# A change to a kernel

A Trainium2 kernel in Tile. Each change is traced through the code before it is run; then its result is given, and at the end why.

## The inputs

From the reference program:

~~~python
D_MODEL = 1024
BATCH = 1
SEQ = 512
DEPTH = 2
HEAD_DIM = 64
N_SB_HEADS = 4
N_MOBA_HEADS = 4
N_MLA_HEADS = 4
N_NSA_HEADS = 4
N_MEM_HEADS = 4
MEM_LEN = 256
BRANCH_W = 4 * HEAD_DIM
N_BRANCHES = 5
Q_BLOCK = 128
MOBA_BLOCK = 256
MOBA_TOPK = 3
MLA_Q_RANK = 256
MLA_KV_RANK = 128
MLA_NOPE = 64
MLA_ROPE = 32
MLA_V = 64
ROPE_THETA = 10000.0
NSA_CMP_LEN = 32
NSA_CMP_STRIDE = 16
NSA_SEL_LEN = 64
NSA_TOPN = 16
NSA_WINDOW = 512
NSA_PHI_HIDDEN = 128
N_GROUPS = 4
EXPERTS_PER_GROUP = 4
N_EXPERTS = N_GROUPS * EXPERTS_PER_GROUP
D_EXPERT = 256
TOPK_IN_GROUP = 2
DEEPNORM_ALPHA = (2.0 * DEPTH) ** 0.25
DEEPNORM_BETA = (8.0 * DEPTH) ** -0.25
LN_EPS = 1e-5
RMS_EPS = 1e-6
NEG = -1e30
BIG = 1e30
IN_TOTAL = sum(IN_SIZES)
IN_SPLITS = tuple(int(c) for c in np.cumsum(IN_SIZES)[:-1])
kernel_name = 'hybrid_gated_sparse_mixers_hmoe'
~~~

The reference program's inputs, by name, type and shape:

~~~text
x: float32 [1, 512, 1024]
mem: float32 [1, 256, 1024]
w_in: float32 [2, 1024, 2860]
g_cq: float32 [2, 256]
g_ckv: float32 [2, 128]
w_uq: float32 [2, 256, 384]
w_ukv: float32 [2, 128, 512]
nsa_pe: float32 [2, 32, 64]
w_phi_k1: float32 [2, 2048, 128]
w_phi_k2: float32 [2, 128, 64]
w_phi_v1: float32 [2, 2048, 128]
w_phi_v2: float32 [2, 128, 64]
w_mem_kv: float32 [2, 1024, 512]
w_br: float32 [2, 5, 256, 1024]
w_gate: float32 [2, 5, 1024, 1024]
b_gate: float32 [2, 5, 1024]
w_out: float32 [2, 1024, 1024]
ln1_g: float32 [2, 1024]
ln1_b: float32 [2, 1024]
w_rg: float32 [2, 1024, 4]
b_rg: float32 [2, 4]
w_re: float32 [2, 4, 1024, 4]
b_re: float32 [2, 4, 4]
w_up: float32 [2, 16, 1024, 512]
w_down: float32 [2, 16, 256, 1024]
ln2_g: float32 [2, 1024]
ln2_b: float32 [2, 1024]
~~~

## The kernel

This version passes the check below. Parts that the changes do not touch are left out, as marked.

~~~python
import math
from contextlib import ExitStack
import numpy as np
import concourse.bass as bass
import concourse.tile as tile
from concourse import mybir
F32 = mybir.dt.float32
F32R = mybir.dt.float32r
BF16 = mybir.dt.bfloat16
I32 = mybir.dt.int32
U32 = mybir.dt.uint32
AF = mybir.ActivationFunctionType
ALU = mybir.AluOpType
AX = mybir.AxisListType
P = 128
D = 1024
S = 512
NT = 4
KT = 8
DEPTH = 2
MEM = 256
ALPHA = (2.0 * DEPTH) ** 0.25
LN_EPS = 1e-5
RMS_EPS = 1e-6
NCMP = 31
BIGN = 1e33
CAP = 112
NE = 16
DE = 256
SLOPES = [2.0 ** (-2.0 * (h + 1)) for h in range(4)]
def host_constants():
# ... lines 32 to 42 left out
    half = 16
# ... lines 44 to 58 left out
    v[:, 24:28] = SLOPES
    v[:, 28:30] = q[:, None] + CAP * np.arange(NE - 2, NE) - 65536.0
    c["vec"] = v
    c["iota"] = np.tile(np.arange(CAP, dtype=np.float32), (P, 1))
    return c
class Trunk:
    def __init__(self, tc, A, C, out, dbg=None, upto=None):
        self.tc, self.nc, self.A, self.C, self.out = tc, tc.nc, A, C, out
        self.dbg, self.upto = dbg or {}, upto
        self.uid = 0
    def nm(self, s):
        self.uid += 1
        return f"{s}_{self.uid}"
    def dump(self, name, ap):
        if name in self.dbg:
            self.nc.sync.dma_start(self.dbg[name], ap)
    def sb(self, pool, shape, tag, dt=F32):
        return pool.tile(shape, dt, tag=tag, name=self.nm(tag))
    def ps(self, tag, shape=(P, 512)):
        return self.pp[tag].tile(list(shape), F32, tag=tag, name=self.nm(tag))
    def hi(self, out, in_, scale=None, eng="act"):
        nc = self.nc
        if eng == "act":
            if scale is None:
                nc.scalar.copy(out, in_)
            elif isinstance(scale, float):
                nc.scalar.activation(out, in_, AF.Copy, scale=scale)
            else:
                nc.scalar.activation(out, in_, AF.Copy, scale=scale)
        else:
            if scale is None:
                nc.vector.tensor_copy(out, in_)
            else:
                nc.vector.tensor_scalar(out, in_, scale, None, ALU.mult)
    def lo(self, out, in_, hi, scale=None, eng="dve"):
        nc = self.nc
        e = nc.vector if eng == "dve" else nc.gpsimd
        if scale is None:
            return e.tensor_tensor(out, in_, hi.bitcast(F32), ALU.subtract)
        return e.scalar_tensor_tensor(out, in_, scale, hi.bitcast(F32), ALU.mult, ALU.subtract)
    def mm(self, out, lhsT, rhs, start, stop):
        self.nc.tensor.matmul(out, lhsT, rhs, start=start, stop=stop)
    def mm3(self, out, ah, al, bh, bl, start, stop):
        self.mm(out, ah, bh, start, False)
        self.mm(out, ah, bl, False, False)
        self.mm(out, al, bh, False, stop)
    def tr(self, out, in_, k=P):
        self.nc.tensor.transpose(out, in_, self.ident[:k, :k])
    def load_w(self, src, shape, tag="rw", pool=None):
        t = self.sb(pool or self.wp, [P, 1024 if tag == "rw" else 256], tag)
        n = 1
        for x in shape:
            n *= x
        v = t[:, :n]
        if len(shape) == 2:
            v = v.rearrange("p (a b) -> p a b", a=shape[0])
        if src is not None:
            self.nc.sync.dma_start(v, src)
        return v
    def split_w(self, raw, tag="wh", eng="dve", pool=None):
        a, b = raw.shape[1:]
        n = a * b if tag == "bh" else 1024
        t = self.sb(pool or self.wp, [P, 2, n], tag, F32R)
        h, l = (t[:, i, : a * b].rearrange("p (a b) -> p a b", a=a) for i in range(2))
        self.hi(h, raw)
        self.lo(l, raw, h, eng=eng)
        return h, l
    def cols(self, w, c0, n):
        return w[:, c0 : c0 + n].rearrange("(k p) c -> p k c", p=P)
    def fm_tile(self, wh, wl, M=P, N=S, x=None, cut=1):
        o = self.ps("f")
        xh, xl = (self.xh, self.xl) if x is None else x
        for c in range(cut):
            n = slice(c * N // cut, (c + 1) * N // cut)
            for k in range(KT):
                for m, (a, b) in enumerate(((wh, xh), (wh, xl), (wl, xh))):
                    self.nc.tensor.matmul(o[:M, n], a[:, k, :M], b[:, k, n], start=c + k + m == 0, stop=k == KT - 1 and m == 2,
                                          skip_group_check=cut > 1)
        return o
    def fm_chunk(self, w, c0, use, n=2, cut=1):
        for j in range(n):
            h, l = self.split_w(self.load_w(self.cols(w, c0 + j * P, P), (KT, P)))
            use(j, self.fm_tile(h, l, cut=cut))
            yield
# ... lines 143 to 146 left out
        def part(g, kk, t):
            if g not in hl:
                hl[g] = self.split_w(self.load_w(w[512 * g : 512 * g + 512, c0 : c0 + 256].rearrange("(k p) c -> p k c", p=P), (4, 256)))
            h, l = hl[g]
            k = 4 * g + kk
            sl = slice(t * P, (t + 1) * P)
            d = o[t // 2][:, 256 * (t % 2) : 256 * (t % 2) + 256]
            for m, (a, b) in enumerate(((xh, h), (xh, l), (xl, h))):
                self.nc.tensor.matmul(d, a[:, k, sl], b[:, kk, :], start=k == 0 and m == 0 and t % 2 == 0,
                                      stop=k == KT - 1 and m == 2, skip_group_check=True)
        its = [(g, kk) for g in range(2) for kk in range(4)]
# ... lines 158 to 167 left out
    H2 = (slice(0, 64), slice(64, 128))
    def q_stack(self, ps, rows, scale):
        q = self.sb(self.ap, [P, S], "qk", F32R)
        other = self.H2[rows.start == 0]
        self.hi(q[rows, :], ps[rows, :S], scale)
        self.lo(q[other, :], ps[rows, :S], q[rows, :], scale)
        return q
    def k_pair(self, ps, n=S):
        kh = [self.sb(self.ap, [P, S], "qk", F32R) for _ in range(2)]
        kl = self.sb(self.ap, [P, S], "qk", F32R)
        for r, k in zip(self.H2, kh):
            other = self.H2[r.start == 0]
            self.hi(k[r, :n], ps[r, :n])
            self.hi(k[other, :n], ps[r, :n])
            self.lo(kl[r, :n], ps[r, :n], k[r, :n])
        return [(kh[0], kl, self.H2[0]), (kh[1], kl, self.H2[1])]
    def v_split(self, ps, nh=4):
        v = self.sb(self.ap, [P, nh, P], "v", F32R)
        src = ps[:, : nh * 64].rearrange("p (h d) -> p h d", d=64)
        self.hi(v[:, :, 0:64], src)
        self.lo(v[:, :, 64:128], src, v[:, :, 0:64])
        return v
    def score_block(self, i, L, passes, strip, slope=1.0, gate=None, causal=False):
# ... lines 191 to 204 left out
        else:
            nc.vector.tensor_reduce(mn, s[:, :L], AX.X, ALU.min)
            src = s[:, :L]
        nc.scalar.activation(e[:, :L], src, AF.Exp, bias=mn, scale=-1.0, accum_out=st[:, 1:2])
        nc.vector.reciprocal(st[:, 2:3], st[:, 1:2])
        if gate is None:
# ... lines 211 to 214 left out
    def to_pt(self, e, nb, dst):
        t = self.ps("pt")
        for b in range(nb):
            self.tr(t[:, b * P : (b + 1) * P], e[:, b * P : (b + 1) * P])
        src = t[:, : nb * P].rearrange("p (b q) -> p b q", q=P)
        h, l = dst
        self.hi(h, src)
        self.lo(l, src, h)
    def pv_out(self, pv, o32, at):
        tmp = self.sb(self.ap, [P, S], "ot")
        self.nc.scalar.copy(tmp[0:64, :], pv[64:128, :S])
        self.nc.vector.tensor_tensor(o32[at, :], pv[0:64, :S], tmp[0:64, :], ALU.add)
    def o_split(self, o32):
        o = self.sb(self.gp, [P, 2, S], "oh", F32R)
        h, l = o[:, 0, :], o[:, 1, :]
        self.hi(h, o32)
        self.lo(l, o32, h)
        return h, l
    def o_tile(self):
        return self.sb(self.gp, [P, S], "oo")
    def pt_tiles(self):
        h = self.sb(self.ap, [P, 13 * P], "pth", F32R)
        l = self.sb(self.ap, [P, 13 * P], "ptl", F32R)
        return h, l
    def causal_dst(self, pt, i, rev=False):
        out = []
        for t in pt:
            v = t.rearrange("p (c q) -> p c q", q=P)
            a = v[:, i : i + 3 * i + 1 : 3, :]
            out.append(a)
        return out
    def causal_pv(self, pv, pt, vt, start, stop):
        for j in range(NT):
            n = S - P * j
            c0 = (j + 3 * j) * P
            for m, t in enumerate(pt):
                self.mm(pv[:, P * j : S], vt(j), t[:, c0 : c0 + n], start and j == 0 and m == 0, stop and j == NT - 1 and m == 1)
    def causal_head(self, passes, vt, strip=0, slope=1.0):
        pt = self.pt_tiles()
        for i in range(NT):
            L = P * (i + 1)
            e = self.score_block(i, L, passes, self.strip[:, 384 - P * i : 512] if strip == 0 else None, slope, causal=strip == 1)
            self.to_pt(e, i + 1, self.causal_dst(pt, i))
        pv = self.ps("pv")
        self.causal_pv(pv, pt, vt, True, True)
        return pv
    def std_passes(self, q, k, qr=None):
        kh, kl, r = k
        return [(lambda sl: q[:, sl], lambda sl: kh[:, sl]), (lambda sl: q[r, sl], lambda sl: kl[r, sl])]
    def mem_kv(self, l):
        A = self.A
# ... lines 266 to 289 left out
        def __init__(self, tiles):
            self.tiles = tiles
        def __getitem__(self, at):
            return self.tiles[at[1]][:, at[2]]
    def mem_q(self, l, cut=1):
        self.mq = []
        def use(j, ps):
            for r in self.H2:
                self.mq.append(self.q_stack(ps, r, -0.125))
        yield from self.fm_chunk(self.A["w_in"][l], 2604, use, cut=cut)
# ... lines 300 to 317 left out
    def sb_v(self, l, outer="k"):
        self.sv = []
        yield from self.tm_chunk(self.A["w_in"][l], 512, lambda t, ps: self.sv.append(self.v_split(ps)), outer=outer)
# ... lines 321 to 323 left out
        def useq(j, ps):
            for r in self.H2:
                self.sq.append(self.q_stack(ps, r, 0.125))
        def usek(j, ps):
            self.sk += self.k_pair(ps)
# ... lines 329 to 334 left out
    def sb_att(self, l, out):
        nc = self.nc
        for pr in range(2):
            o32 = self.o_tile()
            out.append(o32)
            for hh in range(2):
# ... lines 341 to 343 left out
                for i in range(NT):
                    L = P * (i + 1)
# ... lines 346 to 350 left out
                    t = self.sb(self.ap, [P, 516], "ne")
                    nc.scalar.activation(t[:, :L], s[:, :L], AF.Tanh, scale=0.5)
                    nc.vector.tensor_scalar(t[:, :L], t[:, :L], -0.5, 0.5, ALU.mult, ALU.add)
                    u = self.sb(self.ap, [P, 516], "ne")
                    nc.vector.memset(u[:, L : L + 1], 1.0)
                    nc.vector.tensor_tensor_scan(u[:, :L][:, ::-1], t[:, :L][:, ::-1], self.zeros.to_broadcast([P, L]), 1.0, ALU.mult, ALU.add)
                    nc.vector.tensor_tensor(t[:, :L], u[:, 1 : L + 1], u[:, :L], ALU.subtract)
                    self.to_pt(t, i + 1, self.causal_dst(pt, i))
# ... lines 359 to 366 left out
        def useq(j, ps):
            for r in self.H2:
                self.bq.append(self.q_stack(ps, r, -0.125 / SLOPES[len(self.bq)]))
        def usek(j, ps):
            self.bk += self.k_pair(ps)
# ... lines 372 to 380 left out
    def moba_att(self, l, out):
        for pr in range(2):
            o32 = self.o_tile()
            out.append(o32)
            for hh in range(2):
                h = 2 * pr + hh
                q, k = self.bq[h], self.bk[h]
                pv = self.causal_head(self.std_passes(q, k), lambda j: self.bv[j][:, h, :], 0, SLOPES[h])
                self.pv_out(pv, o32, self.H2[hh])
                yield
            self.dump(f"o_moba{pr}_{l}", o32)
    def mla_qkv(self, l):
        nc, A = self.nc, self.A
        w = A["w_in"][l]
        SC = -(96.0 ** -0.5)
        self.lq, self.lk, self.lv = [], [], []
        cq, sq, cc = {}, {}, {}
        for j, c0 in ((2, 1792), (0, 1536), (1, 1664)):
            h, lw = self.split_w(self.load_w(self.cols(w, c0, P), (KT, P)))
            p = self.fm_tile(h, lw)
            cq[j] = self.sb(self.ap, [P, S], "mt")
            nc.scalar.copy(cq[j], p)
            sq[j] = self.sb(self.ap, [P, 516], "ne")
            nc.scalar.activation(sq[j][:, :S], p, AF.Square)
# ... lines 405 to 418 left out
        u = self.sb(self.wp, [P, 2, 1024], "wh", F32R)
# ... lines 420 to 445 left out
        def normed(c, js):
            rb = self.ps("s")
            for t in range(NT):
                self.tr(rb[:, t * P : (t + 1) * P], rk[:, c + 2 * t : c + 2 * t + 1].to_broadcast([P, P]))
            for j in js:
                x, g = cq[j], self.pcol[:, 40 + j : 41 + j]
                nc.vector.tensor_tensor(x, x, rb, ALU.mult)
                cc[j] = self.sb(self.ap, [P, 2, S], "cp", F32R)
                self.hi(cc[j][:, 0, :], x, g)
                self.lo(cc[j][:, 1, :], x, cc[j][:, 0, :], g)
# ... lines 456 to 511 left out
    def mla_att(self, l, out):
        for pr in range(2):
            o32 = self.o_tile()
            out.append(o32)
            for hh in range(2):
                h = 2 * pr + hh
                (qa, qb), (ka, kb) = self.lq[h], self.lk[h]
                K = slice(0, 96)
# ... lines 520 to 527 left out
        nc, A = self.nc, self.A
        w = A["w_in"][l]
        pe = self.sb(self.ap, [P, 2, 2, 64], "kt")
# ... lines 531 to 537 left out
        def tile_of(c0, c1):
            raw = self.load_w(None, (KT, P))
            nc.sync.dma_start(raw[:, :, 0:64], self.cols(w, 2208 + c0, 64))
            nc.sync.dma_start(raw[:, :, 64:128], self.cols(w, 2208 + c1, 64))
            return self.fm_tile(*self.split_w(raw))
# ... lines 543 to 574 left out
        w2 = self.sb(self.ap, [P, 2, 64], "kt")
# ... lines 576 to 614 left out
        def useq(j, ps):
            for r in self.H2:
                self.nq.append(self.q_stack(ps, r, -0.125 / SLOPES[len(self.nq)]))
# ... lines 618 to 620 left out
    def nsa_att(self, l, out):
# ... lines 622 to 652 left out
        for pr in range(2):
# ... lines 654 to 673 left out
            self.dump(f"o_nsa{pr}_{l}", o32)
    def gates(self, l, b, o, first):
        nc, A = self.nc, self.A
        if first:
# ... lines 678 to 697 left out
    def setup(self):
        nc, C = self.nc, self.C
        cp = self.cp
        def ld(name, shape, src=None, tag=None):
            t = cp.tile(shape, F32, tag=tag or name, name=tag or name)
            nc.sync.dma_start(t, C[name] if src is None else src)
            return t
        self.ident = ld("mats", [P, P], C["mats"][:, 0, :], "ident")
        self.zeros = cp.tile([P, 1], F32, tag="zeros", name="zeros")
        nc.vector.memset(self.zeros, 0.0)
        self.ones = cp.tile([P, 2], F32, tag="ones", name="ones")
        nc.vector.memset(self.ones, 1.0)
        self.mhalf = cp.tile([P, 16], F32, tag="mhalf", name="mhalf")
        nc.vector.memset(self.mhalf, -0.5)
        self.onesb = cp.tile([P, P], BF16, tag="onesb", name="onesb")
        nc.vector.memset(self.onesb, 1.0)
        self.trib = cp.tile([P, P], BF16, tag="trib", name="trib")
        self.gate = cp.tile([P, NT, 12], F32, tag="gate", name="gate")
        self.ld = ld
    def setup_rest(self):
        C, ld = self.C, self.ld
        self.mask = ld("mask", [P, P + 1])
        self.strip = ld("strip", [P, S])
        self.vec = ld("vec", [P, 48])
        self.prio = self.vec[:, 32:48]
        self.cstrip = ld("cstrip", [P, NT, 32])
        self.rope = ld("rope", [P, S])
        tri = self.sb(self.base, [P, P], "mg")
        self.nc.sync.dma_start(tri, C["mats"][:, 1, :])
        self.nc.vector.tensor_copy(self.trib, tri)
    def layer_cols(self, l):
        nc, A = self.nc, self.A
# ... lines 730 to 735 left out
        ps = self.ps("f")
# ... lines 737 to 741 left out
    def x_tile(self, src, t, tag="f"):
        for g in range(2):
            x = self.ps(tag)
            for j in range(4):
                self.tr(x[:, j * P : (j + 1) * P], src[:, (4 * g + j) * P : (4 * g + j + 1) * P])
            v = x.rearrange("p (k q) -> p k q", q=P)
            h = self.xh[:, 4 * g : 4 * g + 4, t * P : (t + 1) * P]
            self.hi(h, v)
            self.lo(self.xl[:, 4 * g : 4 * g + 4, t * P : (t + 1) * P], v, h)
    @staticmethod
    def weave(*parts):
        at = sorted(((j + 0.5 + 0.01 * i) / n, i) for i, (g, n) in enumerate(parts) for j in range(n))
        for _, i in at:
            next(parts[i][0], None)
        for g, _ in parts:
            for _ in g:
                pass
    def start(self, l):
        A = self.A
        if l == 0:
            self.new_x()
            xs = []
            for t in range(NT):
                xs.append(self.sb(self.ap, [P, D], ("pth", "ptl", "cp", "cp")[t]))
                self.nc.sync.dma_start(xs[t], A["x"][0, t * P : (t + 1) * P, :])
            for t in range(NT):
                self.x_tile(xs[t], t, ("f", "pv")[t % 2] if t < 0 else "f")
# ... lines 769 to 800 left out
    def new_x(self):
        self.xh = self.sb(self.base, [P, KT, S], "xh", F32R)
        self.xl = self.sb(self.base, [P, KT, S], "xl", F32R)
    def fill_rows(self, n, after):
        with self.tc.issue_after(after.ins):
            self.nc.gpsimd.dma_start(self.xd[n * CAP : (n + 1) * CAP, :].rearrange("p (a c) -> p a c", c=S),
                                     self.rope[:CAP].unsqueeze(1).to_broadcast([CAP, 2, S]))
    def norm(self, st, eps=LN_EPS):
        nc = self.nc
        mv = self.sb(self.rp, [P, 4], "mv")
        nc.vector.bn_aggr(mv[:, 0:2], st)
        nc.vector.tensor_scalar(mv[:, 1:2], mv[:, 1:2], eps, None, ALU.add)
        nc.gpsimd.tensor_tensor(mv[:, 2:3], mv[:, 1:2], self.mhalf[:, 0:1], ALU.pow)
        nc.vector.tensor_scalar(mv[:, 0:1], mv[:, 0:1], -1.0, None, ALU.mult)
        nc.vector.tensor_tensor(mv[:, 3:4], mv[:, 0:1], mv[:, 2:3], ALU.mult)
        return mv[:, 0:1], mv[:, 2:3], mv[:, 3:4]
    def affine(self, out, x, gb):
        self.nc.vector.tensor_tensor(out, x, gb[0], ALU.mult)
        self.nc.gpsimd.tensor_tensor(out, out, gb[1], ALU.add)
    def ln_params(self, which, l, pool, tag):
        t = self.sb(pool, [P, 2, D], tag)
        for j, n in enumerate(("g", "b")):
            self.nc.scalar.dma_start(t[:, j, :], self.A[f"ln{which}_{n}"][l].unsqueeze(0).to_broadcast([P, D]))
        return t[:, 0, :], t[:, 1, :]
    def w_out(self, l, h_dram):
        nc, A, tc = self.nc, self.A, self.tc
        mg = self.mg
        w = A["w_out"][l]
        last = self.nwh + self.neh
        pieces = [(p, k) for p in range(2) for k in range(KT)]
        wt = {}
        def weights(n):
            while len(wt) < min(n, len(pieces)):
                p, k = pieces[len(wt)]
                tag, pool = self.hl_slot()
                h, lw = self.split_w(self.load_w(w[k * P : (k + 1) * P, :], (1, D)), tag, "pool" if (p, k) in self.wo_pool else "dve", pool)
                wt[p, k] = h[:, 0, :], lw[:, 0, :]
# ... lines 838 to 845 left out
        with tc.tile_pool(name=f"hr{l}", bufs=1, reuse_waits="tile") as hrp:
            hrp = self.bufs(hrp)
            hrs, todo = {}, []
            def rows(t):
                hrs[t] = self.sb(hrp, [P, D], "hr")
                nc.scalar.dma_start(hrs[t], h_dram[t * P : (t + 1) * P, :])
            def tick(n=1):
                for x in list(todo):
                    x[0] -= n
                    while x[0] <= 0:
                        d = next(x[1], None)
                        if d is None:
                            todo.remove(x)
                            break
                        x[0] = d
            for p in range(2):
                ts = (2 * p, 2 * p + 1)
                o = {(t, half): self.ps("pv" if t % 2 and half else "f") for t in ts for half in range(2)}
                def mul(t, half, k):
                    c = slice(512 * half, 512 * half + 512)
                    sl = slice(t * P, (t + 1) * P)
                    self.mm3(o[t, half], mh[:, k, sl], ml[:, k, sl], wt[p, k][0][:, c], wt[p, k][1][:, c], k == 0, k == KT - 1)
                    tick()
                for k in range(KT - last):
                    weights(8 * p + k + 2)
                    for t in ts:
# ... lines 872 to 880 left out
                for t in ts:
                    g = self.rows_done(t, [o[t, half] for half in range(2)], hrs[t], gb, hrp)
                    for half in range(2):
                        for k in range(KT - last, KT):
                            mul(t, half, k)
                            if p == 0 and t % 2 and half:
                                weights(8 + k - (KT - last))
                        if half == 0:
                            todo.append([next(g), g])
# ... lines 890 to 897 left out
    def rows_done(self, t, o, hr, gb, pool):
# ... lines 899 to 902 left out
        for half in range(2):
# ... lines 904 to 909 left out
        for half in range(2):
# ... lines 911 to 914 left out
        nc.vector.scalar_tensor_tensor(lg, lg, r, self.rb[:, 0, :], ALU.mult, ALU.add)
        nc.scalar.activation(hr, hr, AF.Identity, bias=shift, scale=r)
        for n in ((slice(0, D),) if t < NT - 1 else (slice(512, D), slice(0, 512))):
            e = nc.vector if n.stop == 512 else nc.gpsimd
# ... lines 919 to 933 left out
    def router_w(self, l, pool):
        nc, A = self.nc, self.A
# ... lines 936 to 939 left out
        rb = self.sb(pool, [P, 20], "h1T")
        nc.scalar.dma_start(rb[:, 0:4], A["b_rg"][l].unsqueeze(0).to_broadcast([P, 4]))
        nc.scalar.dma_start(rb[:, 4:20], A["b_re"][l].rearrange("g e -> (g e)").unsqueeze(0).to_broadcast([P, 16]))
        self.wr = self.sb(pool, [P, KT, 20], "wr")
        nc.vector.tensor_tensor(self.wr, raw, self.pcol[:, 43:51].unsqueeze(2).to_broadcast([P, KT, 20]), ALU.mult)
        o = self.ps("s")
        for k in range(KT):
            self.mm(o[:, :20], self.pcol[:, 51 + k : 52 + k].to_broadcast([P, P]), raw[:, k, :], k == 0, k == KT - 1)
        for k in range(KT):
            self.mm(o[:, 32:52], self.ones[:, 0:1].to_broadcast([P, P]), self.wr[:, k, :], k == 0, k == KT - 1)
        self.rb = self.sb(pool, [P, 2, 20], "rb")
        nc.vector.tensor_tensor(self.rb[:, 0, :], o[:, :20], rb, ALU.add)
        nc.vector.tensor_copy(self.rb[:, 1, :], o[:, 32:52])
    def logits_in(self, x, half, pool):
        xT = self.sb(pool, [P, 4, P], "h1T")
        ps = self.ps("s")
        for j in range(4):
            k = 4 * half + j
            self.tr(ps[:, j * P : (j + 1) * P], x[:, k * P : (k + 1) * P])
        self.nc.scalar.copy(xT, ps.rearrange("p (k q) -> p k q", q=P))
        return xT
    def logits(self, o, xT, half):
        for j in range(4):
            k = 4 * half + j
            self.mm(o[:, :20], xT[:, j, :], self.wr[:, k, :], k == 0, k == KT - 1)
    def route_start(self):
        rp = self.rp
        self.lg = self.sb(rp, [P, NT, 20], "lg")
        self.gm = self.sb(rp, [P, NT], "gm")
        self.ev = self.sb(rp, [P, NT, 2], "ev")
        self.M = self.sb(rp, [P, NT, 2, 16], "M")
        self.own = self.sb(rp, [P, NT, 16], "own")
        self.sidx = self.sb(rp, [P, NT, 2], "sidx", I32)
        self.cb = self.sb(rp, [P, NT + 1, 16], "cb", BF16)
        self.nc.vector.memset(self.cb[:, 0, :], 0.0)
        self.scat = []
    def first_max(self, v, mx):
        V = self.nc.vector
        k = self.sb(self.rp, [P, 5], "gk")
        V.tensor_reduce(mx, v, AX.X, ALU.max)
        V.scalar_tensor_tensor(k[:, 0:4], v, mx, self.prio[:, 12:], ALU.is_equal, ALU.mult)
        V.tensor_reduce(k[:, 4:5], k[:, 0:4], AX.X, ALU.max)
        return k
    def route(self, t, lg):
# ... lines 984 to 988 left out
        V.tensor_tensor(el.rearrange("p (g e) -> p g e", g=4), lg[:, 4:20].rearrange("p (g e) -> p g e", g=4),
                        goh.unsqueeze(2).to_broadcast([P, 4, 4]), ALU.add)
        M, v, z = self.M[:, t], self.sb(rp, [P, 2, 8], "v8"), self.sb(rp, [P, 2, 16], "z")
        V.max(v[:, 0], el)
# ... lines 993 to 1002 left out
    def places(self, t, mb):
        nc, rp = self.nc, self.rp
        V = nc.vector
        M = self.M[:, t]
# ... lines 1007 to 1009 left out
        slot, tmp = self.sb(rp, [P, 16], "slot"), self.sb(rp, [P, 2, 16], "rtmp")
        rank = tmp[:, 0]
        V.tensor_scalar(slot, rk[:, :16], float(self.cap), 65536.0, ALU.is_ge, ALU.mult)
        V.tensor_tensor(rank, rk[:, :16], self.vec[:, 8:24], ALU.add)
        V.tensor_tensor(slot, slot, rank, ALU.add)
        V.scalar_tensor_tensor(self.own[:, t], mb, -65536.0, slot, ALU.mult, ALU.add)
        si = self.sb(rp, [P, 2], "si")
        V.tensor_tensor(tmp, M, slot.unsqueeze(1).to_broadcast([P, 2, 16]), ALU.mult)
        V.tensor_reduce(si, tmp, AX.X, ALU.add)
        self.routed = V.tensor_copy(self.sidx[:, t, :], si)
        for c in range(2):
# ... lines 1021 to 1023 left out
            for o in self.scat:
                self.tc.declare_no_dep(i.ins, o.ins, reason="rows of other tokens")
            self.scat.append(i)
    def route_rest(self):
        nc, rp = self.nc, self.rp
        V = nc.vector
        tot = self.ps("pt")
        self.mm(tot[:, :16], self.onesb, self.cb[:, NT, :], True, True)
        cnt = self.sb(rp, [P, 2], "cnt")
        V.tensor_reduce(cnt[:, 0:1], tot[:, :16], AX.X, ALU.max)
        self.cnt = self.sb(rp, [P, 1], "cnti", I32)
        V.tensor_copy(self.cnt, cnt[:, 0:1])
        tmp = self.sb(self.ep, [P, NT, 2, 16], "rbig")
        tm2 = self.sb(self.ep, [P, NT, 2, 16], "rbig")
        w = self.sb(rp, [P, 8, NT, 2], "rw")
        V.tensor_tensor(tmp, self.M, self.own.unsqueeze(2).to_broadcast([P, NT, 2, 16]), ALU.mult)
        V.tensor_reduce(w[:, 0], tmp, AX.X, ALU.add)
        V.tensor_tensor(tm2, self.M.rearrange("p t c e -> p (t c) e"), self.vec[:, 8:24].unsqueeze(1).to_broadcast([P, NT * 2, 16]), ALU.mult)
        V.tensor_reduce(w[:, 1], tm2, AX.X, ALU.add)
        V.tensor_scalar(w[:, 3], w[:, 0], 0.0, None, ALU.is_ge)
        V.tensor_scalar(w[:, 2], w[:, 0], 0.0, 65536.0, ALU.min, ALU.add)
        V.tensor_scalar(w[:, 1], w[:, 1], float(self.cap - 1), None, ALU.add)
        V.tensor_tensor(w[:, 2], w[:, 2], w[:, 1], ALU.min)
        self.gidx = self.sb(rp, [P, NT, 2], "gidx", I32)
        V.tensor_scalar(w[:, 2], w[:, 2], float((NE - 2) * CAP - 1), None, ALU.min)
        V.tensor_copy(self.gidx, w[:, 2])
        eg = self.sb(rp, [P, NT, 4], "eg")
        V.tensor_tensor(eg, self.lg[:, :, 0:4], self.gm.unsqueeze(2).to_broadcast([P, NT, 4]), ALU.subtract)
        nc.scalar.activation(eg, eg, AF.Exp)
        V.tensor_reduce(w[:, 4, :, 0], eg, AX.X, ALU.add)
        e = w[:, 5]
        V.tensor_tensor(e, self.ev, self.ev[:, :, 0:1].to_broadcast([P, NT, 2]), ALU.subtract)
        nc.scalar.activation(e, e, AF.Exp)
        V.tensor_reduce(w[:, 4, :, 1], e, AX.X, ALU.add)
        V.tensor_tensor(w[:, 6, :, 0], w[:, 4, :, 0], w[:, 4, :, 1], ALU.mult)
        V.reciprocal(w[:, 6, :, 0], w[:, 6, :, 0])
        V.tensor_tensor(e, e, w[:, 6, :, 0:1].to_broadcast([P, NT, 2]), ALU.mult)
        wo = w[:, 7]
        self.wc = self.sb(rp, [P, NT, 2], "wc")
        V.tensor_scalar(e, e, 1.0 / ALPHA, None, ALU.mult)
        V.tensor_tensor(wo, e, w[:, 3], ALU.mult)
        V.tensor_tensor(self.wc, e, wo, ALU.subtract)
        wl = tm2[:, :, :, 0:2]
        V.tensor_tensor(wl, self.M[:, :, :, NE - 2 :], self.wc.unsqueeze(3).to_broadcast([P, NT, 2, 2]), ALU.mult)
        V.tensor_reduce(w[:, 1], wl, AX.X, ALU.add)
        V.tensor_tensor(self.wc, self.wc, w[:, 1], ALU.subtract)
        self.we = w[:, 3]
        V.tensor_tensor(self.we, wl[:, :, 0], wl[:, :, 1], ALU.add)
        V.tensor_tensor(tmp, self.M, wo.unsqueeze(3).to_broadcast([P, NT, 2, 16]), ALU.mult)
        self.ow = self.sb(rp, [P, NT, 16], "ow")
        V.tensor_tensor(self.ow, tmp[:, :, 0], tmp[:, :, 1], ALU.add)
    def swiglu(self, ps, pool, tag, n=P):
        nc = self.nc
        t = self.sb(pool, [P, DE], tag)[:n]
        nc.scalar.activation(t, ps[:n, :DE], AF.Tanh, scale=0.5)
        nc.vector.scalar_tensor_tensor(t, t, 1.0, ps[:n, :DE], ALU.add, ALU.mult)
        nc.vector.tensor_tensor(t, t, ps[:n, DE : 2 * DE], ALU.mult)
        return t
    def past_capacity(self, l):
        nc, A = self.nc, self.A
        for t in range(NT):
            h1T = [self.sb(self.ap, [P, 4, P], "uw") for _ in range(2)]
            w1 = [self.sb(self.ap, [P, 512], "ne") for _ in range(2)]
            for g in range(2):
                ps = self.ps("f")
                for j in range(4):
                    self.tr(ps[:, j * P : (j + 1) * P], self.h1[:, t, (4 * g + j) * P : (4 * g + j + 1) * P])
                nc.scalar.copy(h1T[g], ps.rearrange("p (k q) -> p k q", q=P))
            for e in range(NE):
                up = self.ps("f")
                for k in range(KT):
                    nc.sync.dma_start(w1[k % 2], A["w_up"][l, e, P * k : P * k + P, :])
                    self.mm(up, h1T[k // 4][:, k % 4, :], w1[k % 2], k == 0, k == KT - 1)
                hh = self.swiglu(up, self.gp, "gt")
                tp = self.ps("pv")
                for j in range(2):
                    self.tr(tp[:, j * P : (j + 1) * P], hh[:, j * P : (j + 1) * P])
                hT = self.sb(self.gp, [P, DE], "rb")
                nc.vector.tensor_scalar(hT, tp[:, :DE], 0.5, None, ALU.mult)
                y = [self.ps("pt"), self.ps("pt")]
                for j in range(2):
                    for half in range(2):
                        nc.sync.dma_start(w1[half], A["w_down"][l, e, P * j : P * j + P, 512 * half : 512 * half + 512])
                        self.mm(y[half], hT[:, j * P : (j + 1) * P], w1[half], j == 0, j == 1)
                for half in range(2):
                    c = slice(512 * half, 512 * half + 512)
                    nc.vector.scalar_tensor_tensor(self.h1[:, t, c], y[half], self.ow[:, t, e : e + 1], self.h1[:, t, c], ALU.mult, ALU.add)
    def load_pieces(self, l, n):
        nc, A = self.nc, self.A
        while len(self.pieces) < min(n, 6 * NE):
            e, j = divmod(len(self.pieces), 6)
            pool, tag = self.slots[self.slot % len(self.slots)]
            self.slot += 1
            t = self.sb(pool, [P, 1024], tag)
            if j < 4:
                v = t.rearrange("p (k f) -> p k f", k=2)
                nc.sync.dma_start(v, A["w_up"][l, e, 256 * j : 256 * j + 256, :].rearrange("(k p) f -> p k f", p=P))
            else:
                v = t.rearrange("p (k f) -> p k f", k=1)
                nc.sync.dma_start(v, A["w_down"][l, e, P * (j - 4) : P * (j - 3), :].rearrange("(k p) f -> p k f", p=P))
            self.pieces.append(v)
    def hl_slot(self):
        self.nhi += 1
        return ("wh", self.wp) if (self.nhi - 1) % (self.nwh + self.neh) < self.nwh else ("eh", self.pre)
    def expert_split(self, n):
        if n not in self.hl:
            tag, pool = self.hl_slot()
            self.hl[n] = self.split_w(self.pieces[n], tag, "pool" if (n % 6 in self.pool_lo if n >= self.npre else n in self.pre_pool) else "dve", pool)
        return self.hl.pop(n) if n not in range(self.npre) else self.hl[n]
    def own_rows(self, e, ts):
        if 0 in ts:
            self.xp[e] = [self.ps(("s", "f")[e]) for _ in range(2)]
        for t in ts:
            one = self.one[:, e, t]
            self.nc.vector.tensor_scalar(one, self.iota, self.own[:, t, e : e + 1], 65536.0 - CAP * e, ALU.subtract, ALU.is_equal)
            for g in range(2):
                for j in range(4):
                    k = 4 * g + j
                    self.nc.tensor.matmul(self.xp[e][g][:, j * CAP : (j + 1) * CAP], self.h1[:, t, k * P : (k + 1) * P], one,
                                          start=t == 0 and j == 0, stop=t == NT - 1, skip_group_check=True)
    def rows_in(self, e, q):
        return q.dma_start(self.yb[:CAP, 2 + e % 2, :], self.xd[e * CAP : (e + 1) * CAP, :])
# ... lines 1146 to 1158 left out
    def expert_up(self, l, e, j):
        if j == 0:
            self.up[e] = self.ps("f")
        xh, xl = self.xT[:, e % 2, 0], self.xT[:, e % 2, 1]
        self.load_pieces(l, 6 * e + j + 1)
        h, lw = self.expert_split(6 * e + j)
        up = self.up[e][:CAP]
        for kk in range(2):
            k = 2 * j + kk
            self.mm(up, xh[:, k, :], h[:, kk, :], k == 0, False)
            self.mm(up, xh[:, k, :], lw[:, kk, :], False, False)
            self.mm(up, xl[:, k, :], h[:, kk, :], False, k == KT - 1)
    def expert_down(self, l, e, j, hT, y):
        self.load_pieces(l, 6 * e + 5 + j)
        h, lw = self.expert_split(6 * e + 4 + j)
        js = slice(j * CAP, (j + 1) * CAP)
        for half in range(2):
            c = slice(512 * half, 512 * half + 512)
            self.mm(y[half], hT[:, 0, js], h[:, 0, c], j == 0, False)
            self.mm(y[half], hT[:, 0, js], lw[:, 0, c], False, False)
            self.mm(y[half], hT[:, 1, js], h[:, 0, c], False, j == 1)
    def experts(self, l):
        nc = self.nc
        self.up = {}
        self.rows_in(3, nc.sync)
        for j in range(4):
            self.expert_up(l, 0, j)
# ... lines 1186 to 1188 left out
        for e in range(NE - 1):
            y = self.expert_step(l, e)
            if e < NE - 2:
                yo = self.yb[:CAP, e % 2, :]
                for half in range(2):
                    nc.scalar.copy(yo[:, 512 * half : 512 * half + 512], y[half])
                self.yq.dma_start(self.yd[e * CAP : (e + 1) * CAP, :], yo)
                if e == NE - 3:
# ... lines 1197 to 1200 left out
    def gather(self, t, ys):
        for c, y in enumerate(ys):
            self.nc.gpsimd.indirect_dma_start(
                out=y, out_offset=None, in_=self.yd[:, :],
                in_offset=bass.IndirectOffsetOnAxis(ap=self.gidx[:, t, c : c + 1], axis=0),
                bounds_check=(NE - 2) * CAP - 1, oob_is_err=False)
        return ys
    def expert_step(self, l, e):
        nc = self.nc
        more = e + 1 < NE
        hh = self.swiglu(self.up[e], *((self.ep, "sw") if more else (self.gp, "gt")), CAP)
        if more:
            self.expert_up(l, e + 1, 0)
        tp = self.ps("pv")
        for j in range(2):
            self.tr(tp[:, j * CAP : (j + 1) * CAP], hh[:, j * P : (j + 1) * P], CAP)
        hT = self.sb(self.ep, [P, 2, 2 * CAP], "hT", F32R) if more else self.sb(self.gp, [P, 2, 2 * CAP], "bh", F32R)
        self.hi(hT[:, 0, :], tp[:, : 2 * CAP], 0.5)
        self.lo(hT[:, 1, :], tp[:, : 2 * CAP], hT[:, 0, :], 0.5)
        if more:
            self.expert_up(l, e + 1, 1)
        if e + 2 < NE:
            self.expert_x(e + 2)
            if e + 4 < NE:
                self.rows_in(e + 4, self.xq)
        y = [self.ps("pt")[:CAP], self.ps("pt")[:CAP]]
        for j in range(2):
            self.expert_down(l, e, j, hT, y)
        return y
    def keep(self, y, tag):
        yh, yl = [self.sb(pool, [P, D], t, F32R)[:CAP] for pool, t in tag]
        for half in range(2):
            c = slice(512 * half, 512 * half + 512)
            self.hi(yh[:, c], y[half])
            i = self.lo(yl[:, c], y[half], yh[:, c])
        self.y.append((yh, yl))
        return i
    def last_experts(self, l, y):
        nc = self.nc
        self.nhi, self.y, self.one = 0, [], []
        i = self.keep(y, ((self.ap, "pth"), (self.ap, "ptl")))
        x = self.sb(self.base, [P, 2, D], "xh")
        self.ys.append(self.gather(2, [x[:, 0], x[:, 1]]))
        self.ys.append(self.gather(3, [self.sb(self.ap, [P, D], "cp") for _ in range(2)]))
        for j in range(2):
            own, w = self.ps("s"), self.ps("s")
            for t in range(NT):
                c = slice(t * P, (t + 1) * P)
                self.mm(own[:CAP, c], self.own[:, t, NE - 2 + j : NE - 1 + j].to_broadcast([P, CAP]), self.ident, True, True)
                self.mm(w[:CAP, c], self.we[:, t, j : j + 1].to_broadcast([P, CAP]), self.ident, True, True)
            o = [self.sb(self.gp, [P, S], tag, dt)[:CAP] for tag, dt in (("gt", F32), ("oo", F32R), ("oo", F32R))]
            nc.vector.tensor_copy(o[0], w[:CAP])
            nc.vector.scalar_tensor_tensor(o[0], own[:CAP], self.vec[:CAP, 28 + j : 29 + j], o[0], ALU.is_equal, ALU.mult)
            self.hi(o[1], o[0])
            self.lo(o[2], o[0], o[1])
            self.one.append(o[1:])
        y = self.expert_step(l, NE - 1)
        last = self.keep(y, ((self.gp, "oh"), (self.gp, "oh")))
        n = nc.values_load(self.cnt[0:1, 0:1], min_val=0, max_val=S)
        with self.tc.If(n > self.cap):
            self.past_capacity(l)
        for t in range(NT):
            with self.tc.issue_after((i if t < self.early else last).ins):
                for half in range(2):
                    c = slice(512 * half, 512 * half + 512)
                    x, y = self.h1[:, t, c], [y[:, c] for y in self.ys[t]]
                    if t in self.cmb_pool:
                        nc.scalar.activation(y[0], y[0], AF.Copy, scale=self.wc[:, t, 0:1])
                        nc.gpsimd.tensor_tensor(x, x, y[0], ALU.add)
                    else:
                        nc.vector.scalar_tensor_tensor(x, y[0], self.wc[:, t, 0:1], x, ALU.mult, ALU.add)
                    nc.vector.scalar_tensor_tensor(x, y[1], self.wc[:, t, 1:2], x, ALU.mult, ALU.add)
    def combine(self, l):
        nc = self.nc
        gb = []
        for n in ("g", "b"):
            for half, tag in enumerate(("mt", "mt") if n == "g" else ("mt", "krh")):
                t = self.sb(self.ap, [P, 512], tag)
                nc.sync.dma_start(t, self.A[f"ln2_{n}"][l, 512 * half : 512 * half + 512].unsqueeze(0).to_broadcast([P, 512]))
                gb.append(t)
        last = l == DEPTH - 1
        if not last:
            self.new_x()
            self.layer_cols(l + 1)
        def parts(t):
            h = self.h1[:, t, :]
            st = self.sb(self.rp, [P, 2, 6], "bst")
            halves = [h[:, 512 * i : 512 * i + 512] for i in range(2)]
            for i, x in enumerate(halves):
                o = self.ps("pt")
                c = slice(512 * i, 512 * i + 512)
                for j in range(2):
                    (oh, ol), (yh, yl) = (a[:, t * P : (t + 1) * P] for a in self.one[j]), (a[:, c] for a in self.y[j])
                    self.mm3(o, oh, ol, yh, yl, j == 0, j == 1)
                nc.vector.tensor_tensor(x, x, o, ALU.add)
                nc.vector.bn_stats(st[:, i, :], x)
            _, r, shift = self.norm(st, LN_EPS / ALPHA ** 2)
            for i, x in enumerate(halves):
                nc.scalar.activation(x, x, AF.Identity, bias=shift, scale=r)
                for j in range(2):
                    (nc.gpsimd if (i, j) in self.cmb_gb else nc.vector).tensor_tensor(x, x, gb[2 * j + i], (ALU.mult, ALU.add)[j])
                if last:
                    nc.sync.dma_start(self.out[0, t * P : (t + 1) * P, 512 * i : 512 * i + 512], x)
            yield
            if not last:
                nc.sync.dma_start(self.hd[t * P : (t + 1) * P, :], h)
                if "h2" in self.dbg:
                    nc.sync.dma_start(self.dbg["h2"][t * P : (t + 1) * P, :], h)
                self.x_tile(h, t, "s")
            yield
        return [parts(t) for t in range(NT)]
    def open_gat(self, n):
        st = ExitStack()
        self.gp = self.bufs(st.enter_context(self.tc.tile_pool(name=f"gat{n}", bufs=1, reuse_waits="tile", side="right")))
        return st
    def open_att(self, n):
        st = ExitStack()
        self.ap = self.bufs(st.enter_context(self.tc.tile_pool(name=f"att{n}", bufs=1, reuse_waits="tile")))
        return st
    def layer(self, l, gat, att):
        nc, tc = self.nc, self.tc
        self.start(l)
        last = self.mixer(l)
        att.close()
        for _ in self.gates(l, *last, False):
            pass
        gat.close()
        with tc.tile_pool(name=f"pre{l}", bufs=1, reuse_waits="tile") as pre:
# ... lines 1329 to 1334 left out
            with tc.tile_pool(name=f"exp{l}", bufs=1, reuse_waits="tile") as ep:
                self.ep = self.bufs(ep)
                self.slots += [(self.ep, "re")] * nre
                self.load_pieces(l, nrp + self.nrw + self.nfirst)
                i = self.rows_in(2, nc.sync)
                with tc.issue_after(i.ins):
                    self.load_pieces(l, len(self.slots))
                self.hl = {}
                with tc.issue_after(self.routed.ins):
                    self.route_rest()
                    for j in range(self.npre):
# ... lines 1346 to 1351 left out
    BUFS = dict(rb=2, bh=2, gt=2, oo=4, oh=2, qk=14, v=6, ne=3, st=6, ot=2, mt=3, cp=2, uw=3,
# ... lines 1353 to 1355 left out
    pre_pool = ()
    early = 2
    gap, order = (3, 2, 8), "m01mm021v3v2v3v"
    cmb_pool, cmb_gb = (2, 3), ((1, 1),)
# ... lines 1360 to 1363 left out
    class _Pool:
        def __init__(self, pool, bufs):
            self.pool, self.bufs = pool, bufs
        def tile(self, shape, dt, tag, name):
            return self.pool.tile(shape, dt, tag=tag, name=name, bufs=self.bufs.get(tag, 1))
    def bufs(self, pool):
        return self._Pool(pool, self.BUFS)
    def run(self):
        tc, nc = self.tc, self.nc
        self.cap = getattr(self, "cap", CAP)
        with ExitStack() as ctx:
            self.cp = ctx.enter_context(tc.tile_pool(name="const", bufs=1))
            self.wp = self._Pool(ctx.enter_context(tc.tile_pool(name="wts", bufs=1)), dict(rw=self.nrw, wh=self.nwh))
            self.rp = self.bufs(ctx.enter_context(tc.tile_pool(name="route", bufs=1)))
            self.base = self._Pool(ctx.enter_context(tc.tile_pool(name="base", bufs=1)), {})
            dp = ctx.enter_context(tc.tile_pool(name="rows", bufs=1, space=bass.MemoryType.DRAM))
            self.xd = dp.tile([NE * CAP, D], F32, tag="xd", name="xd")
            self.yd = dp.tile([(NE - 2) * CAP, D], F32, tag="yd", name="yd")
            self.hd = dp.tile([S, D], F32, tag="hd", name="hd")
            self.pp = {}
            for tag, n in (("f", 3), ("s", 2), ("pt", 2), ("pv", 1)):
                self.pp[tag] = ctx.enter_context(tc.tile_pool(name=f"ps_{tag}", bufs=n, space=bass.MemoryType.PSUM))
            self.xq = {'s': nc.sync, 'a': nc.scalar, 'p': nc.gpsimd}[self.qs[0]]
            self.yq = {'s': nc.sync, 'a': nc.scalar, 'p': nc.gpsimd}[self.qs[1]]
            self.setup()
            gat, att = self.open_gat(0), self.open_att(0)
# ... lines 1390 to 1397 left out
_INS = ["x", "mem", "w_in", "g_cq", "g_ckv", "w_uq", "w_ukv", "nsa_pe", "w_phi_k1", "w_phi_k2", "w_phi_v1", "w_phi_v2",
        "w_mem_kv", "w_br", "w_gate", "b_gate", "w_out", "ln1_g", "ln1_b", "w_rg", "b_rg", "w_re", "b_re", "w_up", "w_down",
        "ln2_g", "ln2_b"]
def kernel(**inputs):
# ... lines 1402 to 1407 left out
    arrays, A, C = {}, {}, {}
    for name in _INS:
        a = _np.ascontiguousarray(inputs[name])
        arrays[f"in_{name}_dram"] = a
        A[name] = nc.dram_tensor(f"in_{name}_dram", a.shape, _mybir.dt.from_np(a.dtype), kind="ExternalInput").ap()
    for name, a in host_constants().items():
        arrays[f"const_{name}_dram"] = a
        C[name] = nc.dram_tensor(f"const_{name}_dram", a.shape, _mybir.dt.from_np(a.dtype), kind="ExternalInput").ap()
    out = nc.dram_tensor("out_0_dram", (1, S, D), _mybir.dt.float32, kind="ExternalOutput").ap()
    with _tile.TileContext(nc) as tc:
        Trunk(tc, A, C, out).run()
    r = _run(nc, [arrays], core_ids=[0])
    return r.results[0]["out_0_dram"]
~~~

## The check

Each version is built for the chip and then run in the instruction-level simulator with its race detector on. The run must end, and the outputs must be finite and agree with the reference within bounds. A version can fail by a data race, a semaphore race, a deadlock, NaN or inf, wrong values, a read of memory that it has not written, or a refusal by the build. The simulator fills memory that was never written with NaN and refuses most reads of bytes that still belong to an earlier tile. Tile gives a tile its slot at its first write; tiles of one tag take their slots in the order in which the code first writes them, while other ready work may be reordered; a deadlock over slots is found when the kernel is built.

## Change 1, to the kernel above

~~~diff
--- before.py
+++ after.py
@@ -80,16 +80,16 @@
         nc = self.nc
         if eng == "act":
             if scale is None:
-                nc.scalar.copy(out, in_)
+                return nc.scalar.copy(out, in_)
             elif isinstance(scale, float):
-                nc.scalar.activation(out, in_, AF.Copy, scale=scale)
+                return nc.scalar.activation(out, in_, AF.Copy, scale=scale)
             else:
-                nc.scalar.activation(out, in_, AF.Copy, scale=scale)
+                return nc.scalar.activation(out, in_, AF.Copy, scale=scale)
         else:
             if scale is None:
-                nc.vector.tensor_copy(out, in_)
+                return nc.vector.tensor_copy(out, in_)
             else:
-                nc.vector.tensor_scalar(out, in_, scale, None, ALU.mult)
+                return nc.vector.tensor_scalar(out, in_, scale, None, ALU.mult)
     def lo(self, out, in_, hi, scale=None, eng="dve"):
         nc = self.nc
         e = nc.vector if eng == "dve" else nc.gpsimd
@@ -1085,12 +1085,12 @@
             h1T = [self.sb(self.ap, [P, 4, P], "uw") for _ in range(2)]
             w1 = [self.sb(self.ap, [P, 512], "ne") for _ in range(2)]
             for g in range(2):
-                ps = self.ps("f")
+                ps = self.ps("s")
                 for j in range(4):
                     self.tr(ps[:, j * P : (j + 1) * P], self.h1[:, t, (4 * g + j) * P : (4 * g + j + 1) * P])
                 nc.scalar.copy(h1T[g], ps.rearrange("p (k q) -> p k q", q=P))
             for e in range(NE):
-                up = self.ps("f")
+                up = self.ps("s")
                 for k in range(KT):
                     nc.sync.dma_start(w1[k % 2], A["w_up"][l, e, P * k : P * k + P, :])
                     self.mm(up, h1T[k // 4][:, k % 4, :], w1[k % 2], k == 0, k == KT - 1)
@@ -1231,14 +1231,17 @@
         yh, yl = [self.sb(pool, [P, D], t, F32R)[:CAP] for pool, t in tag]
         for half in range(2):
             c = slice(512 * half, 512 * half + 512)
-            self.hi(yh[:, c], y[half])
+            h = self.hi(yh[:, c], y[half])
             i = self.lo(yl[:, c], y[half], yh[:, c])
         self.y.append((yh, yl))
-        return i
+        return h, i
     def last_experts(self, l, y):
         nc = self.nc
         self.nhi, self.y, self.one = 0, [], []
-        i = self.keep(y, ((self.ap, "pth"), (self.ap, "ptl")))
+        first = self.keep(y, ((self.ap, "pth"), (self.ap, "ptl")))
+        n = nc.values_load(self.cnt[0:1, 0:1], min_val=0, max_val=S)
+        with self.tc.If(n > self.cap):
+            self.past_capacity(l)
         x = self.sb(self.base, [P, 2, D], "xh")
         self.ys.append(self.gather(2, [x[:, 0], x[:, 1]]))
         self.ys.append(self.gather(3, [self.sb(self.ap, [P, D], "cp") for _ in range(2)]))
@@ -1256,11 +1259,9 @@
             self.one.append(o[1:])
         y = self.expert_step(l, NE - 1)
         last = self.keep(y, ((self.gp, "oh"), (self.gp, "oh")))
-        n = nc.values_load(self.cnt[0:1, 0:1], min_val=0, max_val=S)
-        with self.tc.If(n > self.cap):
-            self.past_capacity(l)
         for t in range(NT):
-            with self.tc.issue_after((i if t < self.early else last).ins):
+            h, i = first if t < self.early else last
+            with self.tc.issue_after(h.ins), self.tc.issue_after(i.ins):
                 for half in range(2):
                     c = slice(512 * half, 512 * half + 512)
                     x, y = self.h1[:, t, c], [y[:, c] for y in self.ys[t]]
@@ -1276,7 +1277,7 @@
         for n in ("g", "b"):
             for half, tag in enumerate(("mt", "mt") if n == "g" else ("mt", "krh")):
                 t = self.sb(self.ap, [P, 512], tag)
-                nc.sync.dma_start(t, self.A[f"ln2_{n}"][l, 512 * half : 512 * half + 512].unsqueeze(0).to_broadcast([P, 512]))
+                nc.scalar.dma_start(t, self.A[f"ln2_{n}"][l, 512 * half : 512 * half + 512].unsqueeze(0).to_broadcast([P, 512]))
                 gb.append(t)
         last = l == DEPTH - 1
         if not last:
~~~

### Trace

1. The hunks in order:
 - `hi`: all four arms now return the instruction they create. No buffer changes.
 - `past_capacity`: the transposes `ps` and the accumulator `up` move from PSUM tag "f" (3 banks) to "s" (2 banks).
 - `keep`: returns `h, i`, the last ScalarE copy and the last VectorE subtract.
 - `last_experts`, first part: `values_load`, `If` and `past_capacity` move to just after the first `keep`, before the gathers of t = 2 and 3, the one-hot tiles and `expert_step(l, NE - 1)`.
 - `last_experts`, end: the old block is removed, and the combine runs under two nested `issue_after` contexts.
 - `combine`: the four ln2 loads (tags "mt" x3, "krh") go from the sync queue to the scalar queue.

2. Return values. `keep` binds `h = self.hi(yh[:, c], y[half])` with scale None and eng "act", so `h` is what `nc.scalar.copy` returns. `i` is what `e.tensor_tensor` returns, and the passing code used its `.ins`. Could the scalar copy return something without `.ins`? Printed code takes `.ins` from a VectorE `tensor_copy` (`self.routed`) and from a DMA (`i = self.rows_in(2, nc.sync)`). A ScalarE builder is not used that way in print, but it is a builder of the same kind. Other callers of `hi` ignore the result. Both printed callers of `keep` take the pair: `first` and `last`.

3. Name binding at the end. `h, i = first if t < self.early else last` parses as a pair taken from one conditional. With early = 2: t = 0 and 1 take `first`, t = 2 and 3 take `last`. Inside the loop `y` is rebound to a list, but `self.ys[t]` is read anew each trip and `self.y` keeps the experts' tuples. `n` is used only by the `If` on the next line.

4. Can the two nested edges make a cycle? An edge goes from each traced instruction on that engine to `h` (ScalarE) or `i` (VectorE). Combine instructions come after both `keep` calls in the code, and neither `keep` reads `self.h1` or `self.ys`. For t = 2 the new edge holds `nc.scalar.activation(y[0], ...)` behind the last hi copy, whose input is `expert_step(15)`'s PSUM. That PSUM does not depend on t = 2's combine. No cycle. The edges are ordering only, so even if one context replaced the other, the data edges would remain.

5. What is live when the moved `If` begins? `expert_step(l, 14)` has called `self.expert_up(l, 15, 0)` and `(l, 15, 1)`, so `self.up[15]` occupies one "f" bank. It is read only by `swiglu` in `expert_step(l, 15)`, after the `If`. The trips j = 2 and 3 of `expert_up` lie in unprinted lines of `experts`. Would `past_capacity` take that bank? It no longer asks for "f" at all. It asks for "s", "pv" and "pt".

6. "s", 2 banks, inside the block for t = 0: `ps` g = 0 takes one, g = 1 the other. Each is released by `nc.scalar.copy(h1T[g], ...)`. `up` for e = 0 takes the bank g = 0 left, is read by `swiglu` three times and released; e = 1 takes the next; e = 15 likewise. Only one or two are live at once, so no slot wait needs a later tile. On entry, the "s" users are earlier ones: the `xp` tiles of expert 0 and possibly `expert_x`, whose body is unprinted. Its product is `self.xT`, which `expert_up` reads from SBUF. The last such call is `expert_x(15)` in step e = 13, before all of step 14, so its bank is consumed through to `self.xT` before the block. The "s" tiles `own, w` of `last_experts` now come after the block, so they cannot be held during it.

7. "pt", 2 banks: `y = [self.ps("pt"), self.ps("pt")]` needs both. At entry both belong to `expert_step(14)`'s y. Is everything that reads them in front? The first `keep` reads y[0] and y[1] by `hi` and `lo`, and it is written before the `If`. Nothing later reads that `y`: the name is rebound by `y = self.expert_step(l, NE - 1)`. "pv", 1 bank: step 14's `tp` is read by its `hi` and `lo` for hT, then is free; inside the block `tp` is read by `hT` each expert. Both tags close.

8. SBUF tags in the block, by tiles live at once: ap "uw" 2 of 3, ap "ne" 2 of 3, gp "gt" up to 2, gp "rb" up to 2. The gathers for t = 0 and 1 sit in unprinted lines of `experts`; wherever their tiles are, they were equally live across the old block. The first `keep` holds "pth" and "ptl", as before. What did the old position have live that the new one does not? "oo" x4, "oh" x2, "xh", "cp". The new position has fewer holders. Extra live things include `up[15]` and expert 15's pieces, neither of them in those ap/gp tags: pieces use `self.slots`. After the block "gt" is reused by o[0] and by `swiglu`; the block's tiles are finished by then. No tile is added, so space is unchanged.

9. Values. Does `past_capacity` read the right `self.h1` and `self.ow`? It transposes `h1[:, t]` into h1T before its `scalar_tensor_tensor` adds into that t. The first later writers of h1 are the combine lines, which follow the block in both versions. Between old and new position stand gathers into ys, one-hot tiles, step 15 and the last `keep`; none writes h1. `self.ow` and `self.cnt` are written in `route_rest`, before `experts`. The one-hot tiles read `self.own` and `self.we`, untouched by the block. Addition order onto h1 is the same: overflow first, then ys, then the last two experts.

10. Data in flight over the block: gathers of t = 0 and 1, `yd` stores and perhaps weight loads. The Trainium skill states that a DMA's data has landed only at the full semaphore count. Readers after the block are ordinary traced accesses: the combine reads ys, `expert_down(15)` reads the splits. Moving the branch gives them no untracked access. The gathers of t = 2 and 3 still follow all `yd` stores, through the tracked tile `self.yd`.

11. PE accumulation in the block: `self.mm(up, ..., k == 0, k == KT - 1)` begins with start in a bank of its own. The Trainium skill's PSUM page says such a start clears bits over its 2 KiB bank; `up[15]` is in another bank and needs no more than its data afterwards, if its trips are done. If trips j = 2 and 3 were to follow, its bank would still be untouched. Either way it closes.

12. ln2 loads on the scalar queue: shape [P, 512], fp32 to fp32, broadcast source, no cast and no transpose. The skill's DMA page allows plain copies from ACT, and `ln_params` does such a load there. Could the ACT queue block itself? A load waits for an "mt" or "krh" slot and, with `reuse_waits="tile"`, for the users of earlier tiles on its bytes, all of them written before it in the code. The four tiles need 3 "mt" and 1 "krh". The readers in `combine` multiply or add after the tracked load. Closes.

13. Weighing. No fault follows from the printed lines. The riskiest new access is the read of `self.up[15]` by `swiglu` after a block that recycles PSUM banks; it closes on `up = self.ps("s")` replacing "f". Second is the block's claim on both "pt" banks, closed by the preceding `keep`. Residual doubt lies in unprinted `expert_x`/`experts` and in how nested `issue_after` is handled. The forecast is a pass.

Verdict before the run: it passes the check (chance of passing: 84 in 100).

### Result

The version passed the check.

## Why change 1 passed

A near version deadlocked:

~~~text
DeadlockException: Deadlock detected!
Tile f_1490_7706 (needed by I-7701, BassTileConditionalBlock from kernel.py::1243) is waiting for a slot of tag 'f' of pool 'ps_f' (bufs=3); only 1 of that tag's slots is held (by f_1465_7594), but this control-flow block can't start until as many are free as its body uses.
Tile kt_2578_13779 (needed by I-13780, InstDMACopy from kernel.py::576) is waiting for a slot of tag 'kt' of pool 'att1' (bufs=1); all of that tag's slots are held by kt_2528_13498.
Tile s_1902_10230 (needed by I-10232, InstMatmult from kernel.py::100) is waiting for a slot of tag 's' of pool 'ps_s' (bufs=2); all of that tag's slots are held by s_1897_10213, s_1898_10214.
[cut]
~~~

From that version to this one:

~~~diff
--- before.py
+++ after.py
@@ -1086,10 +1086,10 @@
             w1 = [self.sb(self.ap, [P, 512], "ne") for _ in range(2)]
             for g in range(2):
-                ps = self.ps("f")
+                ps = self.ps("s")
                 for j in range(4):
                     self.tr(ps[:, j * P : (j + 1) * P], self.h1[:, t, (4 * g + j) * P : (4 * g + j + 1) * P])
                 nc.scalar.copy(h1T[g], ps.rearrange("p (k q) -> p k q", q=P))
             for e in range(NE):
-                up = self.ps("f")
+                up = self.ps("s")
                 for k in range(KT):
                     nc.sync.dma_start(w1[k % 2], A["w_up"][l, e, P * k : P * k + P, :])
~~~

The moved `If` now starts while `self.up[15]` is alive. It was allotted by `self.up[e] = self.ps("f")` when `expert_step(l, 14)` called `self.expert_up(l, e + 1, 0)`, and its reader, `swiglu` in `expert_step(l, NE - 1)`, is written after the block. That leaves 2 of the 3 "f" banks free for the whole block.

The message states the deciding rule: "this control-flow block can't start until as many are free as its body uses". In the near version `past_capacity` took `ps` and `up` from "f"; the block was refused although "only 1 of that tag's slots is held". So its body counted as using all 3. The holder `f_1465_7594` is likely `self.up[15]`; the message does not name the source tile. Its release waits for `swiglu` of expert 15, which first writes a "gt" tile; tiles of one tag are first written in code order, and the block's own "gt" tiles come before it, so the wait never ends.

With `ps = self.ps("s")` and `up = self.ps("s")` the block asks for no "f" bank. It asks for "s", "pt" and "pv". The late "s" tiles `own, w` are written after it; both "pt" banks were read by the first `keep`; step 14's "pv" tile was read by its `hi` and `lo`. In the original order the block stood after `expert_step(l, NE - 1)`, so `self.up[15]` had been read before it.

On a chip. No chip run of this version is shown, and a pass in the simulator leaves that open.

The trace in hindsight. The forecast was right. Step 5 decided it: `self.up[15]` stays live over the block, and the body no longer asks for "f". Steps 6 and 7 closed "s", "pt" and "pv". Step 1 miscounts: the diff makes five arms of `hi` return, not four; nothing in the forecast rests on that number. Step 6 judged need by tiles live at once, "Only one or two are live at once", and did not state the block's entry rule, which the message supplies; its closing on "s" also covers that rule, since earlier users end before the block and `own, w` come after. The doubts over the unprinted `expert_x` and `experts`, and over nested `issue_after`, are settled for the build and the simulator by the pass. Step 2 rested on an analogy for `.ins` of a ScalarE copy, now borne out.

To carry over. When a conditional block is moved earlier, list every pool tag its body uses and every tile live across the new position whose last reader comes after the block; the block cannot start until as many slots of each tag are free as its body uses for its own tiles (tiles such as `self.h1`, which hold their slots already, need no free one), even where the body itself holds fewer at once.
